# A change to a kernel

A Trainium2 kernel in Tile. Each change is traced through the code before it is run; then its result is given, and at the end why.

## The inputs

From the reference program:

~~~python
D_MODEL = 1024
BATCH = 1
SEQ = 512
DEPTH = 1
HEAD_DIM = 64
NSA_HEADS = 8
NSA_KV_GROUPS = 2
NSA_HPG = NSA_HEADS // NSA_KV_GROUPS
NSA_WIDTH = NSA_HEADS * HEAD_DIM
NSA_KV_WIDTH = NSA_KV_GROUPS * HEAD_DIM
CMP_LEN = 32
CMP_STRIDE = 16
CMP_HIDDEN = 2 * HEAD_DIM
SLC_BLOCK = 64
SLC_TOPN = 16
WINDOW = 512
MOBA_HEADS = 8
MOBA_WIDTH = MOBA_HEADS * HEAD_DIM
MOBA_BLOCK = 256
MOBA_TOPK = 3
TOTAL_HEADS = NSA_HEADS + MOBA_HEADS
Q_CHUNK = 32
RMS_EPS = 1e-6
COL_WIDTHS = (NSA_WIDTH, 6 * NSA_KV_WIDTH, 3 * NSA_HEADS, NSA_WIDTH, 3 * MOBA_WIDTH, MOBA_WIDTH, 2 * D_MODEL)
IN_COLS = NSA_WIDTH + 6 * NSA_KV_WIDTH + 3 * NSA_HEADS + NSA_WIDTH + 3 * MOBA_WIDTH + MOBA_WIDTH + 2 * D_MODEL
kernel_name = 'hybrid_nsa_moba_gated_block'
_drawn_inputs = setup_inputs
def setup_inputs(seed: int = 0) -> dict:
    key = jax.random.key(seed)
    ks = jax.random.split(key, 13)
    def nrm(k, shape, s):
        return jax.random.normal(k, shape, jnp.float32) * s
    return {
        'x': nrm(ks[0], (BATCH, SEQ, D_MODEL), 1.0),
        'norm_pre': 1.0 + nrm(ks[1], (DEPTH, D_MODEL), 0.1),
        'w_in': nrm(ks[2], (DEPTH, D_MODEL, IN_COLS), D_MODEL ** -0.5),
        'cmp_pe_k': nrm(ks[3], (DEPTH, CMP_LEN, HEAD_DIM), 0.1),
        'cmp_w1_k': nrm(ks[4], (DEPTH, CMP_LEN, HEAD_DIM, CMP_HIDDEN), (CMP_LEN * HEAD_DIM) ** -0.5),
        'cmp_w2_k': nrm(ks[5], (DEPTH, CMP_HIDDEN, HEAD_DIM), CMP_HIDDEN ** -0.5),
        'cmp_pe_v': nrm(ks[6], (DEPTH, CMP_LEN, HEAD_DIM), 0.1),
        'cmp_w1_v': nrm(ks[7], (DEPTH, CMP_LEN, HEAD_DIM, CMP_HIDDEN), (CMP_LEN * HEAD_DIM) ** -0.5),
        'cmp_w2_v': nrm(ks[8], (DEPTH, CMP_HIDDEN, HEAD_DIM), CMP_HIDDEN ** -0.5),
        'w_branch_a': nrm(ks[9], (DEPTH, NSA_WIDTH, D_MODEL), NSA_WIDTH ** -0.5),
        'w_branch_b': nrm(ks[10], (DEPTH, MOBA_WIDTH, D_MODEL), MOBA_WIDTH ** -0.5),
        'w_o': nrm(ks[11], (DEPTH, D_MODEL, D_MODEL), D_MODEL ** -0.5),
        'norm_post': 1.0 + nrm(ks[12], (DEPTH, D_MODEL), 0.1),
    }
def setup_inputs(seed=0):
    import zlib
    import numpy as np
    out = dict(_drawn_inputs(seed))
    spreads = {}
    factors = {'cmp_pe_k': 8.0}
    for name, (base, spread) in spreads.items():
        noise = np.random.default_rng([zlib.crc32(name.encode()), seed]).standard_normal(out[name].shape)
        drawn = base * np.exp(spread * noise) if base else spread * noise
        out[name] = __import__('jax').numpy.asarray(drawn.astype(out[name].dtype))
    for name, factor in factors.items():
        out[name] = (out[name] * factor).astype(out[name].dtype)
    return out
~~~

## The kernel

This version passes the check below. Parts that the changes do not touch are left out, as marked.

~~~python
from contextlib import ExitStack
import numpy as np
import concourse.bass as bass
import concourse.tile as tile
from concourse import mybir
from concourse.masks import make_identity
from concourse._compat import with_exitstack
F32 = mybir.dt.float32
F32R = mybir.dt.float32r
AF = mybir.ActivationFunctionType
ALU = mybir.AluOpType
PSUM = bass.MemoryType.PSUM
T = 512
D = 1024
HD = 64
KT = D // 128
NT = T // 128
G, P = 2, 4
NB = 31
BIG = 1.0e30
EPS = 1e-6
C_QA, C_KC, C_KS, C_VS, C_KW, C_VW = 0, 512, 768, 896, 1024, 1152
C_ZA, C_QB, C_KB, C_VB, C_ZB, C_MG = 1304, 1816, 2328, 2840, 3352, 3864
SLOPES = [float(s) for s in (2.0 ** (-8.0 * np.arange(1, 17) / 16)).astype(np.float32)]
SL_A, SL_B = SLOPES[0::2], SLOPES[1::2]
PO = [0, 128, 384, 768]
TO = {0: 0, 2: 512, 3: 768, 1: 1024}
TQ0 = {0: 0, 1: 1, 2: 2, 3: 2}
@with_exitstack
def hybrid_block(ctx, tc, x, norm_pre, w_in, pe_k, w1_k, w2_k, pe_v, w1_v, w2_v,
# ... lines 31 to 33 left out
    norm_pre, norm_post = norm_pre[0], norm_post[0]
# ... lines 35 to 37 left out
    w2 = {"k": w2_k[0], "v": w2_v[0]}
    act, dve, pool, pe_eng = nc.scalar, nc.vector, nc.gpsimd, nc.tensor
    def enter(**kw):
        return ctx.enter_context(tc.tile_pool(**kw))
    const = enter(name="const", bufs=1)
    wraw = enter(name="wraw", bufs=2)
    wspl = enter(name="wspl", bufs=3)
    psum = enter(name="psum", bufs=2, space=PSUM)
    s4 = enter(name="s4", bufs=14)
    zp = enter(name="zp", bufs=4)
    small = enter(name="small", bufs=2)
    def ps(tag, name):
        return psum.tile([128, 512], F32, tag=tag, name=name)
    def s4tile(name):
        return s4.tile([128, 1024], F32R, tag="s4", name=name)
    mm = pe_eng.matmul
    def f(ap):
        return ap.bitcast(F32)
    def bc_row(v):
        return bass.AP(tensor=v.tensor, offset=v.offset, ap=[[0, 128], [1, D]])
    uh = const.tile([128, KT, T], F32R, name="uh")
    ul = const.tile([128, KT, T], F32R, name="ul")
    ident = const.tile([128, 128], F32, name="ident")
    make_identity(nc, ident)
    neghalf = const.tile([128, 1], F32, name="neghalf")
    pool.memset(neghalf, -0.5)
    def cols(c0, n):
        return w_in[:, c0:c0 + n].rearrange("(k p) c -> p k c", p=128)
    class Chunk:
        def __init__(self, name, load, pieces, gen):
            self.name, self.load, self.pieces, self.gen = name, load, pieces, gen
            self.raw, self.slots = None, {}
        def do_load(self):
            if self.raw is None:
                self.raw = wraw.tile([128, 2048], F32, tag="raw", name="raw_" + self.name)
                self.load(self.raw)
        def split_pieces(self, s):
            def get():
                if s not in self.slots:
                    self.slots[s] = wspl.tile([128, 4096 // 2], F32R, tag="ws", name=f"ws_{self.name}_{s}")
                return self.slots[s]
            res = []
            for fn in self.pieces(s):
                def go(fn=fn):
                    src, hi, lo = fn(self.raw, get())
                    act.activation(hi, src, AF.Copy)
                    dve.tensor_tensor(lo, src, f(hi), op=ALU.subtract)
                res.append(go)
            return res
    def std_pieces(s):
        def piece(k0):
            def fn(raw, slot):
                r = raw.rearrange("p (k c) -> p k c", k=8)[:, k0:k0 + 2, s * 128:(s + 1) * 128]
                v = slot.rearrange("p (h k c) -> p h k c", h=2, k=8)
                return r, v[:, 0, k0:k0 + 2], v[:, 1, k0:k0 + 2]
            return fn
        return [piece(k) for k in range(0, 8, 2)]
    def half_pieces(n):
        kk = 1024 // n
        def pieces(s):
            def piece(k):
                def fn(raw, slot):
                    r = raw.rearrange("p (k c) -> p k c", c=n)[:, s * kk + k]
                    v = slot.rearrange("p (h k c) -> p h k c", h=2, c=n)
                    return r, v[:, 0, k], v[:, 1, k]
                return fn
            return [piece(k) for k in range(kk)]
        return pieces
    def pair_pieces(s):
        def piece(k0):
            def fn(raw, slot):
                r = raw.rearrange("p (k g c) -> p k g c", k=8, g=2)[:, k0:k0 + 2, :, s * 64:(s + 1) * 64]
                v = slot.rearrange("p (h k g c) -> p h k g c", h=2, k=8, g=2)
                return r, v[:, 0, k0:k0 + 2], v[:, 1, k0:k0 + 2]
            return fn
        return [piece(k) for k in range(0, 8, 2)]
    def w1_pieces(s):
        def piece(k0):
            def fn(raw, slot):
                r = raw.rearrange("p (l e) -> p l e", l=16)[:, 8 * s + k0:8 * s + k0 + 2]
                v = slot.rearrange("p (l h e) -> p l h e", l=8, h=2)
                return r, v[:, k0:k0 + 2, 0], v[:, k0:k0 + 2, 1]
            return fn
        return [piece(k) for k in range(0, 8, 2)]
    def proj(slot, dst, kts=range(KT), rh=None, rl=None):
        rh, rl = rh or (lambda k: uh[:, k]), rl or (lambda k: ul[:, k])
        v = slot.rearrange("p (h k c) -> p h k c", h=2, k=8)
        kts = list(kts)
        for n, k in enumerate(kts):
            mm(dst, v[:, 0, k], rh(n), start=(n == 0), stop=False)
            mm(dst, v[:, 0, k], rl(n), start=False, stop=False)
            mm(dst, v[:, 1, k], rh(n), start=False, stop=(n == len(kts) - 1))
            yield 0.65
    def std_gen(name, evac):
        def gen(ch):
            for s in range(2):
                pt = ps("mm", f"mm_{name}_{s}")
                yield from proj(ch.slots[s], pt)
                evac(s, pt)
                yield "slot"
        return gen
    def load_std(c0):
        def load(raw):
            nc.sync.dma_start(raw.rearrange("p (k c) -> p k c", k=8), cols(c0, 256))
        return load
    def load_two(c0, c1):
        def load(raw):
            r = raw.rearrange("p (k g c) -> p k g c", k=8, g=2)
            nc.sync.dma_start(r[:, :, 0], cols(c0, 128))
            nc.sync.dma_start(r[:, :, 1], cols(c1, 128))
        return load
    qs, kst, klo, vst, zs, zpair = {}, {}, {}, {}, {}, {}
    def evac_q(name):
        def evac(pt):
            t = s4tile("q_" + name)
            qs[name] = t
            v = t.rearrange("p (s q) -> p s q", s=2)
            act.activation(v[0:64, 0], pt[0:64], AF.Copy, scale=-0.125)
            act.activation(v[64:128, 1], pt[64:128], AF.Copy, scale=-0.125)
            dve.scalar_tensor_tensor(v[64:128, 0], pt[0:64], -0.125, f(v[0:64, 0]),
                                     op0=ALU.mult, op1=ALU.subtract)
            dve.scalar_tensor_tensor(v[0:64, 1], pt[64:128], -0.125, f(v[64:128, 1]),
                                     op0=ALU.mult, op1=ALU.subtract)
        return evac
    def evac_k(name):
        def evac(pt):
            t = s4tile("k_" + name)
            l = small.tile([128, T], F32R, tag="klo", bufs=4, name="klo_" + name)
            kst[name], klo[name] = t, l
            v = t.rearrange("p (s q) -> p s q", s=2)
            act.activation(v[0:64, 0], pt[0:64], AF.Copy)
            act.activation(v[64:128, 1], pt[64:128], AF.Copy)
            dve.tensor_tensor(l[0:64], pt[0:64], f(v[0:64, 0]), op=ALU.subtract)
            dve.tensor_tensor(l[64:128], pt[64:128], f(v[64:128, 1]), op=ALU.subtract)
            dve.tensor_copy(v[64:128, 0], v[0:64, 0])
            dve.tensor_copy(v[0:64, 1], v[64:128, 1])
        return evac
    def evac_z(idx):
        def evac(pt):
            sg = small.tile([128, T], F32, tag="ev", name=f"sg_{idx}")
            act.activation(sg, pt, AF.Tanh, scale=0.5)
            if idx % 2 == 0:
                zpair[0] = zp.tile([128, 1024], F32, tag="z", name=f"z_{idx}")
            z = zpair[0][:, (idx % 2) * 512:(idx % 2) * 512 + 512]
            zs[idx] = z
            dve.scalar_tensor_tensor(z, sg, 1.0, pt, op0=ALU.add, op1=ALU.mult)
        return evac
    def run(g):
        for _ in g:
            pass
    k2T = {}
    def evac_c(kv):
        def evac(pt):
            t = early.tile([128, 2, 256], F32, name="k2T_" + kv)
            k2T[kv] = t
            v = pt.rearrange("p (t r) -> p t r", r=2)
            act.activation(t[0:64, 0], v[0:64, :, 0], AF.Copy)
            dve.tensor_copy(t[64:128, 0], v[0:64, :, 1])
            act.activation(t[0:64, 1], v[64:128, :, 0], AF.Copy)
            dve.tensor_copy(t[64:128, 1], v[64:128, :, 1])
        return evac
    def w1_gen(kv):
        def gen(ch):
            bh, bl = blk[kv]
            pt = ps("mm", "mm_w1_" + kv)
            for s in range(2):
                v = ch.slots[s].rearrange("p (l e) -> p l e", l=8)
                for l in range(8):
                    lp = 8 * s + l
                    mm(pt[:62, 0:256], bh[:, lp], v[:, l], start=(lp == 0), stop=False)
                    mm(pt[:62, 0:256], bl[:, lp], v[:, l], start=False, stop=(lp == 15))
                    yield 0.22
                yield "slot"
            compress_tail(kv, pt)
        return gen
    def load_w1(kv):
        def load(raw):
            nc.sync.dma_start(raw.rearrange("p (l e) -> p l e", l=16),
                              w1[kv].rearrange("(l r) d e -> (r d) l e", r=2))
        return load
    def vb_gen(c):
        def gen(ch):
            banks = [ps("mm", f"mm_vb{c}_{b}") for b in range(2)]
            for s in range(2):
# ... lines 222 to 249 left out
    def load_pair(c0, c):
        def load(raw):
            r = raw.rearrange("p (k g c) -> p k g c", k=8, g=2)
            for g in range(G):
                nc.sync.dma_start(r[:, :, g], cols(c0 + g * 256 + c * 128, 128))
        return load
    def two_evacs(a, b):
        return lambda s, pt: (a, b)[s](pt)
    mst, mparts, ysp, gtile = {}, {}, {}, {}
    def load_ab(c):
        def load(raw):
            r = raw.rearrange("p (k c) -> p k c", k=8)
            wa = w_a[:, c * 256:c * 256 + 256].rearrange("(g k d) c -> g d k c", g=2, k=4)
            for g in range(2):
                nc.sync.dma_start(r[g * 64:(g + 1) * 64, 0:4], wa[g])
            nc.sync.dma_start(r[:, 4:8], w_b[:, c * 256:c * 256 + 256].rearrange("(k p) c -> p k c", p=128))
        return load
    def gate_evac(which, c):
        def evac(s, pt):
            if s == 0:
                gtile[which] = s4.tile([128, 1024], F32, tag="s4", name=f"g{which}_{c}")
            g = gtile[which][:, s * 512:(s + 1) * 512]
            act.activation(g, pt, AF.Tanh, scale=0.5)
            mparts[which, 2 * c + s] = g
        return evac
    def ab_gen(c):
        def gen(ch):
            for s in range(2):
# ... lines 278 to 288 left out
                if m < 4:
                    t = zp.tile([128, 1024], F32R, tag="z", name=f"m_{m}")
                else:
                    t = (s4 if m < 6 else mp).tile([128, 1024], F32R, tag="s4" if m < 6 else f"m{m}", name=f"m_{m}")
                t = t.rearrange("p (h q) -> p h q", h=2)
                mst[m] = t
                act.activation(t[:, 0], ga, AF.Copy)
                dve.tensor_tensor(t[:, 1], ga, f(t[:, 0]), op=ALU.subtract)
                yield "slot"
        return gen
    def load_wo(n, h):
        def load(raw):
            nc.sync.dma_start(raw.rearrange("p (k c) -> p k c", k=4),
                              w_o[h * 512:(h + 1) * 512, n * 512:(n + 1) * 512]
                              .rearrange("(k p) c -> p k c", p=128))
        return load
    def sel(ch, a, b):
        return Chunk(ch, a, std_pieces, b)
    early_chunks = [
        sel("kcvc", load_std(C_KC), std_gen("kcvc", two_evacs(evac_c("k"), evac_c("v")))),
        sel("ksw", load_two(C_KS, C_KW), std_gen("ksw", two_evacs(evac_k("ks"), evac_k("kw")))),
    ]
    for kv in "kv":
        early_chunks.append(Chunk("w1" + kv, load_w1(kv), w1_pieces, w1_gen(kv)))
    for c in range(2):
        early_chunks.append(Chunk(f"qa{c}", load_pair(C_QA, c), pair_pieces,
                                  std_gen(f"qa{c}", two_evacs(evac_q(f"a{2 * c}"), evac_q(f"a{2 * c + 1}")))))
    za = [Chunk(f"za{c}", load_pair(C_ZA, c), pair_pieces,
# ... lines 317 to 326 left out
    merge_chunks = [ga[0], gb[0], ga[1], gb[1], ab[0], ga[2], gb[2], ab[1], ga[3], gb[3], ab[2], ab[3]]
    wo0_banks = []
    wo1 = {}
    def wo0_gen(h):
        def gen(ch):
            for s in range(2):
                v = ch.slots[s].rearrange("p (h k c) -> p h k c", h=2, k=2)
                for k in range(2):
                    kk = 4 * h + 2 * s + k
                    for tt in range(NT):
                        if kk == 0:
                            wo0_banks.append(ps("st"[tt // 2], f"wo0_{tt}"))
                        a = slice(tt * 128, tt * 128 + 128)
                        o = wo0_banks[tt]
                        mm(o, mst[kk][:, 0, a], v[:, 0, k], start=(kk == 0), stop=False)
                        mm(o, mst[kk][:, 0, a], v[:, 1, k], start=False, stop=False)
                        mm(o, mst[kk][:, 1, a], v[:, 0, k], start=False, stop=(kk == KT - 1))
                        yield 0.65
                yield "slot"
        return gen
    def wo1_gen(h):
        def gen(ch):
            wo1[h] = (ch.slots[0], ch.slots[1])
            yield 0.0
        return gen
    end_chunks = [Chunk(f"wo0{h}", load_wo(0, h), half_pieces(512), wo0_gen(h)) for h in range(2)]
    stream = early_chunks + fill_chunks + merge_chunks + end_chunks
    pos = {c.name: i for i, c in enumerate(stream)}
    state = {"done": -1}
    def stream_gen():
        for i, ch in enumerate(stream):
            for j in (i, i + 1, i + 2):
                if j < len(stream) and (j <= i + 1 or True):
                    if j == i + 2:
                        continue
                    stream[j].do_load()
            if i == 0:
                for s in range(2):
                    for go in ch.split_pieces(s):
                        go()
            nxt = stream[i + 1] if i + 1 < len(stream) else None
            todo = nxt.split_pieces(0) if nxt else []
            s = 0
            for y in ch.gen(ch):
                if y == "slot":
                    for go in todo:
                        go()
                    todo = []
                    if s == 0 and nxt:
                        todo = nxt.split_pieces(1)
                    s += 1
                else:
                    yield y
                    if todo:
                        todo.pop(0)()
            if i + 2 < len(stream):
                stream[i + 2].do_load()
            state["done"] = i
            yield 0.0
    sg = stream_gen()
    def fill(us):
        while us > 0 and (state["done"] < pos["gb1"] or state.get("open")):
            try:
                us -= next(sg)
            except StopIteration:
                return
    def drain_to(name):
        while state["done"] < pos[name]:
            try:
                next(sg)
            except StopIteration:
                return
    early_cm = tc.tile_pool(name="early", bufs=1)
    early = early_cm.__enter__()
    def rstd_of(ss, r, eps):
        dve.tensor_scalar(r, ss, 1.0 / D, eps, op0=ALU.mult, op1=ALU.add)
        pool.tensor_tensor(r, r, neghalf, op=ALU.pow)
    xt = []
    for tt in range(NT):
        t = early.tile([128, D], F32, name=f"x_{tt}")
        (nc.sync if tt % 2 == 0 else nc.scalar).dma_start(t, x[tt * 128:(tt + 1) * 128])
        xt.append(t)
        if tt == 0:
            npre = early.tile([128, D], F32, name="npre")
            nc.scalar.dma_start(npre, bc_row(norm_pre))
        if tt == 1:
            ra = early.tile([128, KT, 280], F32, name="ra")
            nc.sync.dma_start(ra[:, :, 0:128], cols(C_VS, 128))
            nc.sync.dma_start(ra[:, :, 128:280], cols(C_VW, 152))
    wa_hl = early.tile([128, 2, KT, 280], F32R, name="wa_hl")
    gates = const.tile([128, NT, 24], F32, name="gates")
    for tt in range(NT):
        a = slice(tt * 128, tt * 128 + 128)
        sq = s4.tile([128, D], F32, tag="s4", name=f"sq_{tt}")
        ss = early.tile([128, 1], F32, name=f"ss_{tt}")
        r = early.tile([128, 1], F32, name=f"rs_{tt}")
        act.activation(sq, xt[tt], AF.Square, accum_out=ss)
        rstd_of(ss, r, EPS)
        dve.scalar_tensor_tensor(xt[tt], xt[tt], r, npre, op0=ALU.mult, op1=ALU.mult)
        for hlf in range(2):
            pt = ps("t", f"ut_{tt}_{hlf}")
            for k in range(4):
                kk = 4 * hlf + k
                pe_eng.transpose(pt[:, k * 128:(k + 1) * 128], xt[tt][:, kk * 128:(kk + 1) * 128], ident)
            pv = pt.rearrange("p (k t) -> p k t", k=4)
            hi = uh[:, 4 * hlf:4 * hlf + 4, a]
            act.activation(hi, pv, AF.Copy)
            dve.tensor_tensor(ul[:, 4 * hlf:4 * hlf + 4, a], pv, f(hi), op=ALU.subtract)
        if tt == 0:
            for k in range(0, KT, 2):
                act.activation(wa_hl[:, 0, k:k + 2], ra[:, k:k + 2], AF.Copy)
                dve.tensor_tensor(wa_hl[:, 1, k:k + 2], ra[:, k:k + 2], f(wa_hl[:, 0, k:k + 2]), op=ALU.subtract)
    vst["slc"], vst["win"] = s4tile("v_slc"), s4tile("v_win")
    for tt in range(NT):
        a = slice(tt * 128, tt * 128 + 128)
        pt = ps("s", f"pa_{tt}")
        for k in range(KT):
            mm(pt[:, 0:280], uh[:, k, a], wa_hl[:, 0, k], start=(k == 0), stop=False)
            mm(pt[:, 0:280], uh[:, k, a], wa_hl[:, 1, k], start=False, stop=False)
            mm(pt[:, 0:280], ul[:, k, a], wa_hl[:, 0, k], start=False, stop=(k == KT - 1))
        for n, key in enumerate(("slc", "win")):
            src = pt[:, n * 128:(n + 1) * 128].rearrange("p (h d) -> p h d", h=2)
            dst = vst[key].rearrange("p (t h w d) -> p t h w d", t=4, h=2, w=2)
            act.activation(dst[:, tt, :, 0], src, AF.Copy)
            dve.tensor_tensor(dst[:, tt, :, 1], src, f(dst[:, tt, :, 0]), op=ALU.subtract)
        act.activation(gates[:, tt], pt[:, 256:280], AF.Tanh, scale=0.5)
        pool.tensor_scalar(gates[:, tt], gates[:, tt], 0.5, 0.5, op0=ALU.mult, op1=ALU.add)
    early_cm.__exit__(None, None, None)
    early_cm = tc.tile_pool(name="early2", bufs=1)
    early = early_cm.__enter__()
    kcs = const.tile([128, 2, 32], F32R, name="kcs")
    kcl = const.tile([128, 2, 32], F32R, name="kcl")
    pool.memset(f(kcs), 0.0)
    pool.memset(f(kcl), 0.0)
    vcs = const.tile([128, 2, 128], F32R, name="vcs")
    blk, pe2, w2t = {}, {}, {}
    for kv in "kv":
        p16 = early.tile([16, 128], F32, name="p16_" + kv)
        nc.gpsimd.dma_start(p16, pe[kv].rearrange("(l r) d -> l (r d)", r=2))
        w2t[kv] = early.tile([128, 2, 64], F32, name="w2_" + kv)
        for i in range(2 if kv == "k" else 1):
            nc.gpsimd.dma_start(w2t[kv][:, i], w2[kv])
        pt = ps("t", "ps_pe_" + kv)
        pe_eng.transpose(pt[:, 0:16], p16, ident[0:16, 0:16])
        pe2[kv] = early.tile([128, 16], F32, name="pe2_" + kv)
        dve.tensor_copy(pe2[kv], pt[:, 0:16])
    def build_blocks(kv):
        b = early.tile([128, 16, 62], F32, tag="blk", bufs=2, name="blk_" + kv)
        bh = early.tile([128, 16, 62], F32R, name="blkh_" + kv)
        bl = early.tile([128, 16, 62], F32R, name="blkl_" + kv)
        src = k2T[kv].rearrange("p g (n l) -> p l g n", l=8)
        for h in range(2):
            o = b[:, 8 * h:8 * h + 8].rearrange("p l (g n) -> p l g n", g=2)
            dve.tensor_tensor(o, src[:, :, :, h:h + NB],
                              pe2[kv][:, 8 * h:8 * h + 8, None, None].to_broadcast([128, 8, 2, NB]), op=ALU.add)
        act.activation(bh, b, AF.Copy)
        dve.tensor_tensor(bl, b, f(bh), op=ALU.subtract)
        blk[kv] = (bh, bl)
    def compress_tail(kv, pt):
        h0 = early.tile([62, 128], F32, name="h0_" + kv)
        h1 = early.tile([62, 128], F32, name="h1_" + kv)
        act.activation(h0, pt[:62, 0:128], AF.Copy)
        dve.tensor_tensor(h0, pt[:62, 128:256], h0, op=ALU.add)
        act.activation(h1, h0, AF.Tanh, scale=0.5)
        dve.scalar_tensor_tensor(h0, h1, 1.0, h0, op0=ALU.add, op1=ALU.mult)
        ph = ps("t", "ph_" + kv)
        pe_eng.transpose(ph[:, 0:62], h0, ident[0:62, 0:62])
        if kv == "k":
            hT = early.tile([128, 62], F32, name="hT")
            dve.tensor_scalar(hT, ph[:, 0:62], 0.5, None, op0=ALU.mult)
            pk = ps("t", "pk")
            mm(pk[:, 0:62], w2t["k"].rearrange("p a b -> p (a b)"), hT, start=True, stop=True)
            src = pk[:, 0:62].rearrange("p (g n) -> p g n", g=2)
            act.activation(kcs[:, :, 0:NB], src, AF.Copy)
            dve.tensor_tensor(kcl[:, :, 0:NB], src, f(kcs[:, :, 0:NB]), op=ALU.subtract)
        else:
            hr = early.tile([128, 2, 4, 32], F32, name="hr")
            pool.memset(hr, 0.0)
            src = ph[:, 0:62].rearrange("p (g n) -> p g n", g=2)
            for r4 in range(4):
                dve.tensor_scalar(hr[:, :, r4, 0:NB], src, 0.5, None, op0=ALU.mult)
            pv = ps("t", "pv")
            for g in range(G):
                mm(pv[:, g * 64:(g + 1) * 64], hr[:, g].rearrange("p a b -> p (a b)"), w2t["v"][:, 0],
                   start=True, stop=True)
            src = pv[:, 0:128].rearrange("p (g d) -> p g d", g=2)
            act.activation(vcs[:, :, 0:64], src, AF.Copy)
            dve.tensor_tensor(vcs[:, :, 64:128], src, f(vcs[:, :, 0:64]), op=ALU.subtract)
    drain_to("kcvc")
    build_blocks("k")
# ... lines 517 to 519 left out
    att_cm = tc.tile_pool(name="att", bufs=1)
    att = att_cm.__enter__()
    dbase = att.tile([128, T], F32, name="dbase")
    pool.iota(dbase, pattern=[[-1, T]], base=384, channel_multiplier=1, allow_small_or_imprecise_dtypes=True)
    pool.affine_select(out=dbase, in_=dbase, pattern=[[-1, T]], compare_op=ALU.is_ge, fill=BIG,
                       base=384, channel_multiplier=1)
    distc = att.tile([128, NT, 32], F32, name="distc")
    pool.iota(distc, pattern=[[128, NT], [-16, 32]], base=-31, channel_multiplier=1,
              allow_small_or_imprecise_dtypes=True)
    pool.affine_select(out=distc, in_=distc, pattern=[[128, NT], [-16, 32]], compare_op=ALU.is_ge, fill=BIG,
                       base=-31, channel_multiplier=1)
    pool.memset(distc[:, :, NB:32], BIG)
    pth = [att.tile([128, 1408], F32R, name=f"pth{i}") for i in range(2)]
    ptl = [att.tile([128, 1408], F32R, name=f"ptl{i}") for i in range(2)]
    for t in pth + ptl:
        pool.memset(f(t[:, TO[3]:TO[3] + 128]), 0.0)
    pch, pcl, csc = {}, {}, {}
    def cmp_scores(g):
        sp = ps("s", f"sc_{g}")
        r = slice(64 * g, 64 * g + 64)
        for i in range(NT):
            for p in range(P):
                q = qs[f"a{p}"][:, g * 512 + i * 128:g * 512 + i * 128 + 128]
                o = sp[:, i * 128 + p * 32:i * 128 + p * 32 + 32]
                mm(o, q, kcs[:, g], start=True, stop=False)
                mm(o, q[r], kcl[r, g], start=False, stop=True)
        both = s4.tile([128, 1024], F32, tag="s4", name=f"sc_{g}")
        bias, sc = both[:, 0:512], both[:, 512:1024]
        b = bias.rearrange("p (i h n) -> p i h n", i=4, h=4)
        for p in range(P):
            pool.tensor_scalar(b[:, :, p], distc, SL_A[4 * g + p], None, op0=ALU.mult)
        s3 = sc.rearrange("p (a n) -> p a n", n=32)
        dve.tensor_tensor(sc, sp, bias, op=ALU.add)
        st = small.tile([128, 2, 16], F32, tag="cst", name=f"cst_{g}")
        dve.tensor_reduce(st[:, 0], s3, axis=mybir.AxisListType.X, op=ALU.min)
        dve.tensor_scalar(st[:, 0], st[:, 0], 1e20, None, op0=ALU.min)
        dve.tensor_tensor(s3, s3, st[:, 0, :, None].to_broadcast([128, 16, 32]), op=ALU.subtract)
        act.activation(sc, sc, AF.Exp, scale=-1.0)
        dve.tensor_reduce(st[:, 1], s3, axis=mybir.AxisListType.X, op=ALU.add)
        dve.tensor_scalar(st[:, 1], st[:, 1], 1e-30, None, op0=ALU.max)
        dve.reciprocal(st[:, 1], st[:, 1])
        dve.tensor_tensor(st[:, 1].rearrange("p (i h) -> p i h", i=4), st[:, 1].rearrange("p (i h) -> p i h", i=4),
                          gates[:, :, 4 * g:4 * g + 4], op=ALU.mult)
        dve.tensor_tensor(s3, s3, st[:, 1, :, None].to_broadcast([128, 16, 32]), op=ALU.mult)
        csc[g] = sc
    def cmp_transpose(g):
        sc = csc[g]
        tp = ps("t", f"tc_{g}")
        for i in range(NT):
            pe_eng.transpose(tp[:, i * 128:(i + 1) * 128], sc[:, i * 128:(i + 1) * 128], ident)
        h = att.tile([128, T], F32R, name=f"pch_{g}")
        l = att.tile([128, T], F32R, name=f"pcl_{g}")
        act.activation(h, tp, AF.Copy)
        dve.tensor_tensor(l, tp, f(h), op=ALU.subtract)
        pch[g], pcl[g] = h, l
    biases = {}
    def bias_of(key, slope):
        if key not in biases:
            t = att.tile([128, T], F32, tag="bias", bufs=2, name=f"bias_{key}")
            pool.tensor_scalar(t, dbase, slope, None, op0=ALU.mult)
            biases.clear()
            biases[key] = t
        return biases[key]
    pstate = {}
    def qk_part(u, i):
        un = units[u]
        if i == NT - 1:
            pt_ = att.tile([128, 1280], F32, tag="p", bufs=2, name=f"p_{u}")
            st = small.tile([128, 2, 4], F32, tag="st", bufs=3, name=f"st_{u}")
# ... lines 589 to 592 left out
        h = un["half"]
        r = slice(64 * h, 64 * h + 64)
        sp = ps("s", f"s_{u}_{i}")
        q = qs[un["q"]][:, h * 512 + i * 128:h * 512 + i * 128 + 128]
        mm(sp[:, 0:nn], q, kst[un["k"]][:, h * 512:h * 512 + nn], start=True, stop=False)
        mm(sp[:, 0:nn], q[r], klo[un["k"]][r, 0:nn], start=False, stop=True)
        pp = pt_[:, PO[i]:PO[i] + n]
        dve.tensor_tensor_reduce(pp, sp[:, 0:n], bias[:, 384 - 128 * i:512], 1.0, 3.0e38, ALU.add, ALU.min,
                                 st[:, 0, i:i + 1])
        act.activation(pp, pp, AF.Exp, bias=st[:, 0, i:i + 1], scale=-1.0, accum_out=st[:, 1, i:i + 1])
    def norm_part(u):
        un = units[u]
        pt_, st, _ = pstate[u]
        r = st[:, 1]
        dve.tensor_scalar(r, r, 1e-30, None, op0=ALU.max)
        dve.reciprocal(r, r)
        if un["gate"] is not None:
            dve.tensor_tensor(r, r, gates[:, :, un["gate"]], op=ALU.mult)
        for i in range(NT - 1, -1, -1):
            pp = pt_[:, PO[i]:PO[i] + 128 * (i + 1)]
            (dve if i >= 2 else pool).tensor_scalar(pp, pp, st[:, 1, i:i + 1], None, op0=ALU.mult)
    def t_part(u, bank):
        pt_ = pstate[u][0]
        h, l = pth[u % 2], ptl[u % 2]
        tp = ps("t", f"t_{u}_{bank}")
        if bank == 0:
            blocks, c0 = [(0, i) for i in range(4)], TO[0]
# ... lines 620 to 629 left out
    def pv_part(u):
        un = units[u]
        first, last = un["first"], un["last"]
# ... lines 633 to 644 left out
        for j in range(NT):
            q0 = TQ0[j]
            n = 512 - 128 * q0
            mm(o[:, q0 * 128:512], v[:, j, vh], h[:, TO[j]:TO[j] + n], start=(first and j == 0), stop=False)
            mm(o[:, q0 * 128:512], v[:, j, vh], l[:, TO[j]:TO[j] + n], start=False, stop=(last and j == 3))
        if last:
            zt, half = un["z"]
            mine, other = slice(64 * half, 64 * half + 64), slice(64 - 64 * half, 128 - 64 * half)
            t = small.tile([128, T], F32, tag="ev", name=f"ot_{u}")
            act.activation(t[mine], o[other], AF.Copy, scale=0.5)
            dve.scalar_tensor_tensor(t[mine], o[mine], 0.5, t[mine], op0=ALU.mult, op1=ALU.add)
            pool.tensor_tensor(zs[zt][mine], t[mine], zs[zt][mine], op=ALU.mult)
            if half == 1 and zt >= 4:
                split_y(zt - 4)
                split_y(zt)
    def split_y(zt):
        br, n = ("a", zt) if zt < 4 else ("b", zt - 4)
        y = s4tile(f"ys_{br}{n}")
        ysp[br, n] = y
        act.activation(y[:, 0:512], zs[zt], AF.Copy)
        dve.tensor_tensor(y[:, 512:1024], zs[zt], f(y[:, 0:512]), op=ALU.subtract)
    units = []
    for p in range(P):
        for g in range(G):
            for b, kk in ((1, "s"), (2, "w")):
                units.append(dict(q=f"a{p}", half=g, k="k" + kk, v=({"s": "slc", "w": "win"}[kk], g),
                                  slope=SL_A[4 * g + p], bias=f"a{g}{p}", gate=8 * b + 4 * g + p,
                                  cmp=(g, p), first=b == 1, last=b == 2, z=(p, g)))
    NA = len(units)
    for hb in range(8):
        t, h = divmod(hb, 2)
        units.append(dict(q=f"b{t}", half=h, k=f"b{t}", v=(f"b{t}", h), slope=SL_B[hb], bias=f"b{hb}",
                          gate=None, cmp=None, first=True, last=True, z=(4 + t, h)))
    NU = len(units)
    cmp_scores(0)
    def need(u):
        if u >= NA and (u - NA) % 2 == 0:
            drain_to(f"qkb{(u - NA) // 2}")
    per = [5.5 for s in range(NU + 2)]
    for s in range(NU + 2):
        f3 = per[s] / 3
        if s < NU:
            need(s)
            qk_part(s, 3)
            qk_part(s, 2)
        fill(f3)
        if s < NU:
            qk_part(s, 1)
# ... lines 693 to 696 left out
        if s in (1, 2):
            cmp_transpose(s - 1)
        fill(f3)
        if 0 <= s - 2:
            pv_part(s - 2)
        if 0 <= s - 1 < NU:
            t_part(s - 1, 0)
            t_part(s - 1, 1)
        fill(f3)
        if 0 <= s - 1 < NU:
            t_part(s - 1, 2)
    att_cm.__exit__(None, None, None)
    mp = enter(name="mp", bufs=1)
    npost = mp.tile([128, D], F32, name="npost")
    nc.scalar.dma_start(npost, bc_row(norm_post))
    wo1h = mp.tile([128, 2, KT, 512], F32R, name="wo1h")
    run(sg)
    for h in range(2):
        raw = wraw.tile([128, 2048], F32, tag="raw", name=f"raw_wo1{h}")
        load_wo(1, h)(raw)
        r = raw.rearrange("p (k c) -> p k c", k=4)
        for k in range(4):
            act.activation(wo1h[:, 0, 4 * h + k], r[:, k], AF.Copy)
            dve.tensor_tensor(wo1h[:, 1, 4 * h + k], r[:, k], f(wo1h[:, 0, 4 * h + k]), op=ALU.subtract)
    for tt in range(NT):
        a = slice(tt * 128, tt * 128 + 128)
        xr = wraw.tile([128, 2048], F32, tag="raw", name=f"xr_{tt}")[:, 0:D]
        nc.sync.dma_start(xr, x[a])
        o0 = wo0_banks[tt]
        ss = small.tile([128, 4], F32, tag="ss", name=f"sso_{tt}")
        sq = small.tile([128, T], F32, tag="ev", name=f"sqo_{tt}")
        act.activation(sq, o0, AF.Square, accum_out=ss[:, 0:1])
        o1 = ps(("mm", "o")[tt % 2], f"wo1_{tt}")
        for k in range(KT):
            mm(o1, mst[k][:, 0, a], wo1h[:, 0, k], start=(k == 0), stop=False)
            mm(o1, mst[k][:, 0, a], wo1h[:, 1, k], start=False, stop=False)
            mm(o1, mst[k][:, 1, a], wo1h[:, 0, k], start=False, stop=(k == KT - 1))
        sq = small.tile([128, T], F32, tag="ev", name=f"sqp_{tt}")
        act.activation(sq, o1, AF.Square, accum_out=ss[:, 1:2])
        dve.tensor_tensor(ss[:, 2:3], ss[:, 0:1], ss[:, 1:2], op=ALU.add)
        rstd_of(ss[:, 2:3], ss[:, 3:4], 4.0 * EPS)
        for n, o in enumerate((o0, o1)):
            c = slice(n * 512, n * 512 + 512)
            res = small.tile([128, T], F32, tag="ev", name=f"res_{tt}_{n}")
            dve.scalar_tensor_tensor(res, o, ss[:, 3:4], npost[:, c], op0=ALU.mult, op1=ALU.mult)
            dve.tensor_tensor(xr[:, c], res, xr[:, c], op=ALU.add)
            nc.sync.dma_start(out[a, c], xr[:, c])
_INS = ['x', 'norm_pre', 'w_in', 'cmp_pe_k', 'cmp_w1_k', 'cmp_w2_k', 'cmp_pe_v', 'cmp_w1_v', 'cmp_w2_v',
        'w_branch_a', 'w_branch_b', 'w_o', 'norm_post']
_OUTS = [((1, 512, 1024), 'float32')]
def kernel(**inputs):
    import numpy as _np
    import concourse.bacc as _bacc
    import concourse.tile as _tile
    from concourse import mybir as _mybir
    from concourse.bass_utils import run_bass_kernel_spmd as _run
    nc = _bacc.Bacc("TRN2", target_bir_lowering=False, num_devices=1)
    arrays, args = {}, []
    for name in _INS:
        a = _np.ascontiguousarray(inputs[name])
        arrays[f"in_{name}_dram"] = a
        args.append(nc.dram_tensor(f"in_{name}_dram", a.shape, _mybir.dt.from_np(a.dtype), kind="ExternalInput").ap())
    for i, (shape, dtype) in enumerate(_OUTS):
        dt = _mybir.dt.from_np(_np.dtype(dtype))
        args.append(nc.dram_tensor(f"out_{i}_dram", shape, dt, kind="ExternalOutput").ap())
# ... lines 762 to 767 left out
~~~

## The check

Each version is built for the chip and then run in the instruction-level simulator with its race detector on. The run must end, and the outputs must be finite and agree with the reference within bounds. A version can fail by a data race, a semaphore race, a deadlock, NaN or inf, wrong values, a read of memory that it has not written, or a refusal by the build. The simulator fills memory that was never written with NaN and refuses most reads of bytes that still belong to an earlier tile. Tile gives a tile its slot at its first write; tiles of one tag take their slots in the order in which the code first writes them, while other ready work may be reordered; a deadlock over slots is found when the kernel is built.

## Change 1, to the kernel above

~~~diff
--- before.py
+++ after.py
@@ -360,10 +360,6 @@
                     if j == i + 2:
                         continue
                     stream[j].do_load()
-            if i == 0:
-                for s in range(2):
-                    for go in ch.split_pieces(s):
-                        go()
             nxt = stream[i + 1] if i + 1 < len(stream) else None
             todo = nxt.split_pieces(0) if nxt else []
             s = 0
@@ -401,56 +397,159 @@
     def rstd_of(ss, r, eps):
         dve.tensor_scalar(r, ss, 1.0 / D, eps, op0=ALU.mult, op1=ALU.add)
         pool.tensor_tensor(r, r, neghalf, op=ALU.pow)
-    xt = []
-    for tt in range(NT):
-        t = early.tile([128, D], F32, name=f"x_{tt}")
-        (nc.sync if tt % 2 == 0 else nc.scalar).dma_start(t, x[tt * 128:(tt + 1) * 128])
-        xt.append(t)
-        if tt == 0:
-            npre = early.tile([128, D], F32, name="npre")
-            nc.scalar.dma_start(npre, bc_row(norm_pre))
-        if tt == 1:
-            ra = early.tile([128, KT, 280], F32, name="ra")
-            nc.sync.dma_start(ra[:, :, 0:128], cols(C_VS, 128))
-            nc.sync.dma_start(ra[:, :, 128:280], cols(C_VW, 152))
+    warm = const.tile([128, 1], F32, name="warm")
+    act.activation(warm, neghalf, AF.Exp)
+    xt = [early.tile([128, D], F32, name=f"x_{tt}") for tt in range(NT)]
+    npre = early.tile([128, D], F32, name="npre")
+    ra = early.tile([128, KT, 280], F32, name="ra")
     wa_hl = early.tile([128, 2, KT, 280], F32R, name="wa_hl")
     gates = const.tile([128, NT, 24], F32, name="gates")
-    for tt in range(NT):
+    def load_x(tt, parts=1):
+        w = D // parts
+        for c in range(0, D, w):
+            nc.sync.dma_start(xt[tt][:, c:c + w], x[tt * 128:(tt + 1) * 128, c:c + w])
+    def load_ra(h):
+        k = slice(4 * h, 4 * h + 4)
+        nc.sync.dma_start(ra[:, k, 0:128], cols(C_VS, 128)[:, k])
+        nc.sync.dma_start(ra[:, k, 128:280], cols(C_VW, 152)[:, k])
+    load_x(0, 2)
+    nc.sync.dma_start(npre, bc_row(norm_pre))
+    load_x(1)
+    load_ra(0)
+    load_ra(1)
+    load_x(2)
+    load_x(3)
+    stream[0].do_load()
+    cvt = {}
+    for kv in "kv":
+        t = s4.tile([128, 1024], F32, tag="s4", name="cv_" + kv)
+        cvt[kv] = t
+        nc.sync.dma_start(t[0:16, 0:128], pe[kv].rearrange("(l r) d -> l (r d)", r=2))
+        for i in range(2 if kv == "k" else 1):
+            nc.sync.dma_start(t[:, 128 + 64 * i:192 + 64 * i], w2[kv])
+    rs, up, sss = {}, {}, {}
+    def x_stats(tt, parts=1):
+        sq = s4.tile([128, D], F32, tag="s4", name=f"sq_{tt}")
+        ss = early.tile([128, 2], F32, name=f"ss_{tt}")
+        rs[tt] = early.tile([128, 1], F32, name=f"rs_{tt}")
+        w = D // parts
+        for n in range(parts):
+            act.activation(sq[:, n * w:n * w + w], xt[tt][:, n * w:n * w + w], AF.Square, accum_out=ss[:, n:n + 1])
+        sss[tt] = ss
+        if parts == 2:
+            dve.tensor_tensor(ss[:, 0:1], ss[:, 0:1], ss[:, 1:2], op=ALU.add)
+            x_stats_r(tt)
+    def x_stats_act(tt):
+        x_stats(tt)
+    def x_stats_r(tt):
+        rstd_of(sss[tt][:, 0:1], rs[tt], EPS)
+    def x_scale(tt, h):
+        c = slice(512 * h, 512 * h + 512)
+        dve.scalar_tensor_tensor(xt[tt][:, c], xt[tt][:, c], rs[tt], npre[:, c], op0=ALU.mult, op1=ALU.mult)
+    def x_transpose(tt, h):
+        pt = ps("to"[h], f"ut_{tt}_{h}")
+        for k in range(4):
+            kk = 4 * h + k
+            pe_eng.transpose(pt[:, k * 128:(k + 1) * 128], xt[tt][:, kk * 128:(kk + 1) * 128], ident)
+        hi = uh[:, 4 * h:4 * h + 4, tt * 128:tt * 128 + 128]
+        up[tt, h] = (pt.rearrange("p (k t) -> p k t", k=4), hi)
+        act.activation(hi, up[tt, h][0], AF.Copy)
+    def x_low(tt, h):
+        pv, hi = up[tt, h]
+        dve.tensor_tensor(ul[:, 4 * h:4 * h + 4, tt * 128:tt * 128 + 128], pv, f(hi), op=ALU.subtract)
+    def wa_hi(k):
+        act.activation(wa_hl[:, 0, k:k + 2], ra[:, k:k + 2], AF.Copy)
+    def wa_lo(k):
+        dve.tensor_tensor(wa_hl[:, 1, k:k + 2], ra[:, k:k + 2], f(wa_hl[:, 0, k:k + 2]), op=ALU.subtract)
+    vst["slc"], vst["win"] = s4tile("v_slc"), s4tile("v_win")
+    apt = {}
+    def a_mm(tt, parts):
         a = slice(tt * 128, tt * 128 + 128)
-        sq = s4.tile([128, D], F32, tag="s4", name=f"sq_{tt}")
-        ss = early.tile([128, 1], F32, name=f"ss_{tt}")
-        r = early.tile([128, 1], F32, name=f"rs_{tt}")
-        act.activation(sq, xt[tt], AF.Square, accum_out=ss)
-        rstd_of(ss, r, EPS)
-        dve.scalar_tensor_tensor(xt[tt], xt[tt], r, npre, op0=ALU.mult, op1=ALU.mult)
-        for hlf in range(2):
-            pt = ps("t", f"ut_{tt}_{hlf}")
-            for k in range(4):
-                kk = 4 * hlf + k
-                pe_eng.transpose(pt[:, k * 128:(k + 1) * 128], xt[tt][:, kk * 128:(kk + 1) * 128], ident)
-            pv = pt.rearrange("p (k t) -> p k t", k=4)
-            hi = uh[:, 4 * hlf:4 * hlf + 4, a]
-            act.activation(hi, pv, AF.Copy)
-            dve.tensor_tensor(ul[:, 4 * hlf:4 * hlf + 4, a], pv, f(hi), op=ALU.subtract)
-        if tt == 0:
-            for k in range(0, KT, 2):
-                act.activation(wa_hl[:, 0, k:k + 2], ra[:, k:k + 2], AF.Copy)
-                dve.tensor_tensor(wa_hl[:, 1, k:k + 2], ra[:, k:k + 2], f(wa_hl[:, 0, k:k + 2]), op=ALU.subtract)
-    vst["slc"], vst["win"] = s4tile("v_slc"), s4tile("v_win")
-    for tt in range(NT):
-        a = slice(tt * 128, tt * 128 + 128)
-        pt = ps("s", f"pa_{tt}")
-        for k in range(KT):
-            mm(pt[:, 0:280], uh[:, k, a], wa_hl[:, 0, k], start=(k == 0), stop=False)
-            mm(pt[:, 0:280], uh[:, k, a], wa_hl[:, 1, k], start=False, stop=False)
-            mm(pt[:, 0:280], ul[:, k, a], wa_hl[:, 0, k], start=False, stop=(k == KT - 1))
+        if tt not in apt:
+            apt[tt] = ps("s", f"pa_{tt}")
+        pt = apt[tt]
+        for n in parts:
+            u, h = ((uh, 0), (ul, 0), (uh, 1))[n]
+            for k in range(KT):
+                mm(pt[:, 0:280], u[:, k, a], wa_hl[:, h, k], start=(n == 0 and k == 0), stop=(n == 2 and k == KT - 1))
+    def a_views(tt):
         for n, key in enumerate(("slc", "win")):
-            src = pt[:, n * 128:(n + 1) * 128].rearrange("p (h d) -> p h d", h=2)
             dst = vst[key].rearrange("p (t h w d) -> p t h w d", t=4, h=2, w=2)
-            act.activation(dst[:, tt, :, 0], src, AF.Copy)
-            dve.tensor_tensor(dst[:, tt, :, 1], src, f(dst[:, tt, :, 0]), op=ALU.subtract)
-        act.activation(gates[:, tt], pt[:, 256:280], AF.Tanh, scale=0.5)
+            yield apt[tt][:, n * 128:(n + 1) * 128].rearrange("p (h d) -> p h d", h=2), dst[:, tt, :, 0], dst[:, tt, :, 1]
+    def a_evac_act(tt):
+        for src, hi, lo in a_views(tt):
+            act.activation(hi, src, AF.Copy)
+        act.activation(gates[:, tt], apt[tt][:, 256:280], AF.Tanh, scale=0.5)
         pool.tensor_scalar(gates[:, tt], gates[:, tt], 0.5, 0.5, op0=ALU.mult, op1=ALU.add)
+    def a_evac_dve(tt):
+        for src, hi, lo in a_views(tt):
+            dve.tensor_tensor(lo, src, f(hi), op=ALU.subtract)
+    first = [p for sl in range(2) for p in stream[0].split_pieces(sl)]
+    both = (0, 1)
+    wt = ps("mm", "warmup")
+    def keep_warm(n):
+        for _ in range(n):
+            mm(wt[:, 0:128], ident, ident, start=True, stop=True)
+    with tc.manual_schedule():
+        keep_warm(13)
+        x_stats(0, 2)
+        for h in both:
+            x_scale(0, h)
+        for h in both:
+            x_transpose(0, h)
+        keep_warm(8)
+        wa_hi(0)
+        x_stats_act(1)
+        for h in both:
+            x_low(0, h)
+        wa_lo(0)
+        x_stats_r(1)
+        wa_hi(2)
+        wa_hi(4)
+        wa_hi(6)
+        for h in both:
+            x_scale(1, h)
+        a_mm(0, (0, 1))
+        wa_lo(2)
+        wa_lo(4)
+        wa_lo(6)
+        for h in both:
+            x_transpose(1, h)
+        x_stats_act(2)
+        a_mm(0, (2,))
+        for h in both:
+            x_low(1, h)
+        x_stats_r(2)
+        x_stats_act(3)
+        for h in both:
+            x_scale(2, h)
+        x_stats_r(3)
+        a_mm(1, (0, 1, 2))
+        for h in both:
+            x_transpose(2, h)
+        a_evac_act(0)
+        a_evac_dve(0)
+        for h in both:
+            x_low(2, h)
+        for h in both:
+            x_scale(3, h)
+        a_mm(2, (0, 1))
+        for h in both:
+            x_transpose(3, h)
+        for h in both:
+            x_low(3, h)
+        a_mm(2, (2,))
+        a_evac_act(1)
+        a_evac_dve(1)
+        a_mm(3, (0, 1, 2))
+        for p in first[:4]:
+            p()
+        a_evac_act(2)
+        a_evac_dve(2)
+        for p in first[4:]:
+            p()
+        a_evac_act(3)
+        a_evac_dve(3)
     early_cm.__exit__(None, None, None)
     early_cm = tc.tile_pool(name="early2", bufs=1)
     early = early_cm.__enter__()
@@ -461,14 +560,11 @@
     vcs = const.tile([128, 2, 128], F32R, name="vcs")
     blk, pe2, w2t = {}, {}, {}
     for kv in "kv":
-        p16 = early.tile([16, 128], F32, name="p16_" + kv)
-        nc.gpsimd.dma_start(p16, pe[kv].rearrange("(l r) d -> l (r d)", r=2))
-        w2t[kv] = early.tile([128, 2, 64], F32, name="w2_" + kv)
-        for i in range(2 if kv == "k" else 1):
-            nc.gpsimd.dma_start(w2t[kv][:, i], w2[kv])
+        t = cvt[kv]
+        w2t[kv] = t[:, 128:256].rearrange("p (a b) -> p a b", a=2)
         pt = ps("t", "ps_pe_" + kv)
-        pe_eng.transpose(pt[:, 0:16], p16, ident[0:16, 0:16])
-        pe2[kv] = early.tile([128, 16], F32, name="pe2_" + kv)
+        pe_eng.transpose(pt[:, 0:16], t[0:16, 0:128], ident[0:16, 0:16])
+        pe2[kv] = t[:, 256:272]
         dve.tensor_copy(pe2[kv], pt[:, 0:16])
     def build_blocks(kv):
         b = early.tile([128, 16, 62], F32, tag="blk", bufs=2, name="blk_" + kv)
@@ -543,6 +639,7 @@
                 o = sp[:, i * 128 + p * 32:i * 128 + p * 32 + 32]
                 mm(o, q, kcs[:, g], start=True, stop=False)
                 mm(o, q[r], kcl[r, g], start=False, stop=True)
+                fill(0.6 if p % 2 else 0.0)
         both = s4.tile([128, 1024], F32, tag="s4", name=f"sc_{g}")
         bias, sc = both[:, 0:512], both[:, 512:1024]
         b = bias.rearrange("p (i h n) -> p i h n", i=4, h=4)
@@ -722,24 +819,30 @@
         a = slice(tt * 128, tt * 128 + 128)
         xr = wraw.tile([128, 2048], F32, tag="raw", name=f"xr_{tt}")[:, 0:D]
         nc.sync.dma_start(xr, x[a])
-        o0 = wo0_banks[tt]
         ss = small.tile([128, 4], F32, tag="ss", name=f"sso_{tt}")
-        sq = small.tile([128, T], F32, tag="ev", name=f"sqo_{tt}")
-        act.activation(sq, o0, AF.Square, accum_out=ss[:, 0:1])
-        o1 = ps(("mm", "o")[tt % 2], f"wo1_{tt}")
-        for k in range(KT):
-            mm(o1, mst[k][:, 0, a], wo1h[:, 0, k], start=(k == 0), stop=False)
-            mm(o1, mst[k][:, 0, a], wo1h[:, 1, k], start=False, stop=False)
-            mm(o1, mst[k][:, 1, a], wo1h[:, 0, k], start=False, stop=(k == KT - 1))
-        sq = small.tile([128, T], F32, tag="ev", name=f"sqp_{tt}")
-        act.activation(sq, o1, AF.Square, accum_out=ss[:, 1:2])
-        dve.tensor_tensor(ss[:, 2:3], ss[:, 0:1], ss[:, 1:2], op=ALU.add)
-        rstd_of(ss[:, 2:3], ss[:, 3:4], 4.0 * EPS)
-        for n, o in enumerate((o0, o1)):
+        r = ss[:, 3:4]
+        scaled = []
+        for n in range(2):
+            if n == 0:
+                o = wo0_banks[tt]
+            else:
+                o = ps(("mm", "o")[tt % 2], f"wo1_{tt}")
+                for k in range(KT):
+                    mm(o, mst[k][:, 0, a], wo1h[:, 0, k], start=(k == 0), stop=False)
+                    mm(o, mst[k][:, 0, a], wo1h[:, 1, k], start=False, stop=False)
+                    mm(o, mst[k][:, 1, a], wo1h[:, 0, k], start=False, stop=(k == KT - 1))
+            sq = small.tile([128, T], F32, tag="ev", name=f"sqo_{tt}_{n}")
+            act.activation(sq, o, AF.Square, accum_out=ss[:, n:n + 1])
+            t = mp.tile([128, T], F32, tag="res", bufs=3, name=f"res_{tt}_{n}")
+            dve.tensor_tensor(t, o, npost[:, n * 512:n * 512 + 512], op=ALU.mult)
+            scaled.append(t)
+            if n == 0:
+                dve.tensor_scalar(ss[:, 2:3], ss[:, 0:1], 1.0 / D, 4.0 * EPS, op0=ALU.mult, op1=ALU.add)
+        dve.scalar_tensor_tensor(r, ss[:, 1:2], 1.0 / D, ss[:, 2:3], op0=ALU.mult, op1=ALU.add)
+        pool.tensor_tensor(r, r, neghalf, op=ALU.pow)
+        for n in range(2):
             c = slice(n * 512, n * 512 + 512)
-            res = small.tile([128, T], F32, tag="ev", name=f"res_{tt}_{n}")
-            dve.scalar_tensor_tensor(res, o, ss[:, 3:4], npost[:, c], op0=ALU.mult, op1=ALU.mult)
-            dve.tensor_tensor(xr[:, c], res, xr[:, c], op=ALU.add)
+            dve.scalar_tensor_tensor(xr[:, c], scaled[n], r, xr[:, c], op0=ALU.mult, op1=ALU.add)
             nc.sync.dma_start(out[a, c], xr[:, c])
 _INS = ['x', 'norm_pre', 'w_in', 'cmp_pe_k', 'cmp_w1_k', 'cmp_w2_k', 'cmp_pe_v', 'cmp_w1_v', 'cmp_w2_v',
         'w_branch_a', 'w_branch_b', 'w_o', 'norm_post']
~~~

### Trace

1. Hunks in order.
 - `stream_gen`: the `i == 0` splitting of chunk 0 is removed. It touches tag "ws".
 - Prologue: new const tile `warm`; x, npre and ra loads all go on `nc.sync`; two s4 tiles `cv_k` and `cv_v`; the norm, transpose and projection work is cut into helpers and placed inside `tc.manual_schedule()`. PSUM tags are "t", "o", "s" and "mm".
 - `w2t` and `pe2` become views of `cvt[kv]`.
 - `cmp_scores`: a `fill(0.6)` is added after odd p.
 - Tail: the products go to a new tag "res" in `mp`, bufs=3, and the rstd arithmetic is regrouped.

2. Chunk 0. Who now writes `ws_kcvc_0/1`? `first` holds 4+4 closures, and `first[:4]` and `first[4:]` call all of them. Each reads `self.raw`, which `stream[0].do_load()` sets earlier, and the guard `if self.raw is None` makes the later call a no-op. Two of three "ws" slots are taken and chunk 1's s=0 takes the third, as before. Closed.

3. PSUM "s" in the manual block, 2 slots. pa_0 and pa_1 are opened by `a_mm(0,(0,1))` and `a_mm(1,...)`. pa_2 is first written at `a_mm(2,(0,1))`, after `a_evac_act(0)` and `a_evac_dve(0)`. pa_3 at `a_mm(3,...)` comes after both evacuations of 1. No program-order cycle arises.

4. PSUM "t" and "o", 2 slots each. ut_2 needs ut_0 free: both `x_low(0,h)` stand earlier. ut_3 needs ut_1: `x_low(1,h)` stands earlier. `wt` takes one "mm" slot and nothing reads it. Its `ident` operands are F32 128x128 and its 128 columns fit in a bank.

5. Producers before consumers. `a_mm(0,(0,1))` reads `wa_hl[:,0]` for all k; `wa_hi` 0, 2, 4, 6 precede it. It reads ul block 0; `x_low(0,h)` precedes. Part 2 reads `wa_hl[:,1]`; `wa_lo` 0 to 6 precede. Token block 2 has `x_transpose(2)` and `x_low(2)` before `a_mm(2)`; block 3 likewise. `rs[1..3]` come from `x_stats_r` before `x_scale`. For one part only `ss[:,0:1]` is written, and only that is read.

6. Accumulation group of pa_0: start only at n==0, k==0 and stop at n==2, k==7. The transposes between the two calls go to other banks. The Trainium skill's PSUM page confines the clearing of written-bits to the bank of the output, so the open sum keeps its bits.

7. The `cvt` views. `t[0:16,0:128]` is loaded by DMA and transposed. `t[:,128:256]` for k gets both halves; for v only 128:192, and the v branch reads `w2t["v"][:, 0]`. The slots suffice.

8. Fill inside `cmp_scores`. Does it break an open group? Each pair ends with `stop=True` before the fill. Eight calls of 0.6 advance the stream by several microseconds per g. Stream work uses "mm" banks and later s4 tiles; `vb_gen` is partly left out, so its tiles are not judged. Gates taken earlier wait on releases by attention units whose q, k and v tiles already stand earlier in stream order. No cycle shows.

9. Tail arithmetic: ss2 = ss0/D + 4eps, r = ss1/D + ss2, then power -0.5; output = o*npost*r + x. This equals the old formula. "res" has 3 slots, and the fourth tile needs res_0 of the previous tt, whose reader `dve.scalar_tensor_tensor(xr...)` stands earlier. No slot cycle.

10. SBUF space at `mp`, since it grows by 3 x 2048 = 6144 bytes per partition. Persistent pools, in bytes:
 - const: uh 16384, ul 16384, ident 512, neghalf 32, warm 32 (padded), gates 384, kcs 256, kcl 256, vcs 1024 = 35264.
 - wraw 2 x 8192 = 16384.
 - wspl 3 x 8192 = 24576.
 - s4 14 x 4096 = 57344.
 - zp 4 x 4096 = 16384.
 - small: klo 4 x 2048 = 8192, ev 2 x 2048 = 4096, cst 2 x 128 = 256, st 3 x 32 = 96, ss 2 x 32 = 64; total 12704.
 Sum: 35264 + 16384 + 24576 + 57344 + 16384 + 12704 = 162656.

11. mp: npost 4096; wo1h 2 x 8 x 512 x 4 = 32768; m6 and m7 from `f"m{m}"`, 2 x 4096 = 8192; res 6144. Total 51200. With the persistent pools: 162656 + 51200 = 213856. The Trainium skill's SBUF page gives 224 KiB active less 16 KiB descriptor scratch, about 208 KiB, that is 212992. The excess is about 1,000 bytes.

12. Does that count agree with the passing code? Old mp phase: 162624 + 45056 = 207680, which fits. Old early phase: x 16384 + npre 4096 + ra 8960 + wa_hl 17920 + eight small tiles 256 = 47616, so 210240, which also fits. att: 2048 + 512 + 22528 + 8192 + 4096 + 10240 = 47616, so about 210240 as well. The limit of about 208 KiB is consistent with all three, and the new early phase is 162656 + 47616 = 210272, still inside.

13. Could padding explain the excess? Unpadded, neghalf and warm save 56 and ss saves 32, too little. att is closed before `mp = enter(...)`, so it is not counted. Moving DMAs off `nc.gpsimd` does not show a smaller scratch; the constructor call printed passes no such setting. Hidden lines could only add tiles to these pools.

14. Weighing: scheduling order, slots, reads and arithmetic all closed on printed lines. The one open fault is the mp pool, which with the "res" tag needs 213856 bytes against about 208 KiB, or about 212,800. It would be met at build, before any run, on every schedule. The forecast is a refusal for lack of SBUF space; the doubt is the exact usable limit.

Verdict before the run: the build refuses it (chance of passing: 24 in 100).

### Result

The version was refused by the build.

~~~text
ValueError: Not enough space for pool "mp" with 50 kb per partition, max_allocated=0 in MemoryType.SB. There was 49 kb per partition left
  Pool allocated at kernel.py:41
  line 866, in kernel: hybrid_block(tc, *args)
~~~

## Trying a fix

Steps 10, 11 and 14 found this fault. The message's 50 kb is the 51200 bytes of pool "mp"; its 49 kb left is about 212,800 less 162656, or about 50,100 bytes. The three "res" slots are the cause. One slot fewer suffices, because `scaled` holds only two tiles at a time.

~~~diff
--- before.py
+++ after.py
@@ -834,5 +834,5 @@
             sq = small.tile([128, T], F32, tag="ev", name=f"sqo_{tt}_{n}")
             act.activation(sq, o, AF.Square, accum_out=ss[:, n:n + 1])
-            t = mp.tile([128, T], F32, tag="res", bufs=3, name=f"res_{tt}_{n}")
+            t = mp.tile([128, T], F32, tag="res", bufs=2, name=f"res_{tt}_{n}")
             dve.tensor_tensor(t, o, npost[:, n * 512:n * 512 + 512], op=ALU.mult)
             scaled.append(t)
~~~

Two "res" slots take 4096 bytes, so "mp" needs 49152 of the about 50,100 left, with about 1,000 to spare. Both products of one `tt` fit, and their readers stand before the next `tt` writes. No slot cycle arises there. What remains is a second fault hidden by the build error: the `fill` in `cmp_scores` pulls partly unprinted stream work forward, and the manual block has not yet run. Both look sound on printed lines, so a pass is likely. Chance of passing: 83 in 100.

The patched version passed the check.

The pass confirms that two "res" slots let `mp` fit, and that no later fault showed in the simulator; the patched version was not run on a chip. The patch cures the fault. It gives up the third slot: the first product of a `tt` now waits for the release of the first product of the previous `tt`. The prologue, the fills and the tail passed together; no run tested one of them alone.

## Why change 1 failed

The rule that decides is that a pool must fit whole in the bytes per partition that the pools still open leave; the message states it, and the usable 208 KiB comes from the Trainium skill's SBUF page. Before the change the `res` tiles used the "ev" slots of `small`, which were already counted, so `mp` needed only 45056 bytes.

On a chip. The build refuses this version, so no program exists and nothing reaches a chip.

The trace in hindsight. The forecast was right. Steps 10 and 11 decided it, and step 12 checked the limit against three phases that build; these sums hold when recounted. The message settles the doubt over the usable limit and bears out step 13 on the scratch size. Step 8 rested partly on the left-out lines of `vb_gen`. Steps 10 to 13 also pass over the pool "early2", whose close is not among the printed lines; the message's 49 kb matches the sum without it, so it was closed by then. The trace named no second fault, and the pass of the patched version agrees with what it closed on the prologue, the fills and the tail arithmetic, all of which that version keeps.

To carry over. When a change adds tiles, tags or slots to a pool, add up in bytes per partition all the pools that are open together with it, and compare the total with the usable SBUF, as the phases that already build can confirm.
